# A change to a kernel

A Trainium2 kernel in Tile. Each change is traced through the code before it is run; then its result is given, and at the end why.

## The inputs

From the reference program:

~~~python
D_MODEL = 1024
BATCH = 1
SEQ = 2048
DEPTH = 1
GRID_W = 64
CTX_LEN = 256
POOL_WIDTH = 512
POOL_WINDOWS = (2, 4, 8, 16)
POOL_GROUPS = len(POOL_WINDOWS)
POOL_GROUP_DIM = POOL_WIDTH // POOL_GROUPS
MLSTM_HEADS = 4
QK_HEAD_DIM = 64
V_HEAD_DIM = 128
QK_WIDTH = MLSTM_HEADS * QK_HEAD_DIM
MLSTM_WIDTH = MLSTM_HEADS * V_HEAD_DIM
N_GATES = 4 * MLSTM_HEADS
MIX_WIDTH = POOL_WIDTH + MLSTM_WIDTH
IN_WIDTH = POOL_WIDTH + 2 * QK_WIDTH + 2 * MLSTM_WIDTH + N_GATES
CONV_W = 3
CHUNK = 64
D_FF = -(-8 * D_MODEL // (3 * 256)) * 256
EPS = 1e-6
kernel_name = 'hybrid_pool_mlstm_dit_block'
_drawn_inputs = setup_inputs
def setup_inputs(seed: int = 0) -> dict:
    key = jax.random.key(seed)
    ks = jax.random.split(key, 20)
    f32 = jnp.float32
    nrm = lambda k, shape, s: jax.random.normal(k, shape, f32) * s
    gate_i = nrm(ks[7], (DEPTH, 2 * MLSTM_HEADS), 0.1)
    gate_f = 3.0 + 3.0 * jax.random.uniform(ks[8], (DEPTH, 2 * MLSTM_HEADS), f32)
    return {
        'x': nrm(ks[0], (BATCH, SEQ, D_MODEL), 1.0),
        'c': nrm(ks[1], (BATCH, D_MODEL), 1.0),
        'ctx': nrm(ks[2], (BATCH, CTX_LEN, D_MODEL), 1.0),
        'c_ctx': nrm(ks[3], (D_MODEL,), 1.0),
        'w_ada': nrm(ks[4], (DEPTH, D_MODEL, 6 * D_MODEL), D_MODEL ** -0.5),
        'b_ada': nrm(ks[5], (DEPTH, 6 * D_MODEL), 0.02),
        'norm1': 1.0 + nrm(ks[6], (DEPTH, D_MODEL), 0.02),
        'w_in': nrm(ks[9], (DEPTH, D_MODEL, IN_WIDTH), D_MODEL ** -0.5),
        'conv_qk': nrm(ks[10], (DEPTH, CONV_W, 2 * QK_WIDTH), CONV_W ** -0.5),
        'gate_bias': jnp.concatenate([gate_i, gate_f], axis=-1),
        'pool_w': nrm(ks[11], (DEPTH, POOL_GROUPS, POOL_GROUP_DIM, POOL_GROUP_DIM), POOL_GROUP_DIM ** -0.5),
        'pool_scale': 1.0 + nrm(ks[12], (DEPTH, POOL_WIDTH), 0.02),
        'head_norm': 1.0 + nrm(ks[13], (DEPTH, MLSTM_WIDTH), 0.02),
        'w_out': nrm(ks[14], (DEPTH, MIX_WIDTH, D_MODEL), MIX_WIDTH ** -0.5),
        'norm2': 1.0 + nrm(ks[15], (DEPTH, D_MODEL), 0.02),
        'w_up': nrm(ks[16], (DEPTH, D_MODEL, 2 * D_FF), D_MODEL ** -0.5),
        'w_down': nrm(ks[17], (DEPTH, D_FF, D_MODEL), D_FF ** -0.5),
        'norm_f': 1.0 + nrm(ks[18], (D_MODEL,), 0.02),
    }
def setup_inputs(seed=0):
    import zlib
    import numpy as np
    out = dict(_drawn_inputs(seed))
    spreads = {}
    factors = {'ctx': 22.919,
     'c_ctx': 11.539,
     'norm1': 5.38,
     'pool_scale': 6.681,
     'head_norm': 64.0,
     'norm2': 14.811,
     'norm_f': 8.294}
    for name, (base, spread) in spreads.items():
        noise = np.random.default_rng([zlib.crc32(name.encode()), seed]).standard_normal(out[name].shape)
        drawn = base * np.exp(spread * noise) if base else spread * noise
        out[name] = __import__('jax').numpy.asarray(drawn.astype(out[name].dtype))
    for name, factor in factors.items():
        out[name] = (out[name] * factor).astype(out[name].dtype)
    return out
~~~

## The kernel

This version passes the check below. Parts that the changes do not touch are left out, as marked.

~~~python
from contextlib import ExitStack
import concourse.bass as bass
import concourse.tile as tile
from concourse import mybir
from concourse.masks import make_identity
from concourse._compat import with_exitstack
F32 = mybir.dt.float32
F32R = mybir.dt.float32r
BF16 = mybir.dt.bfloat16
AF = mybir.ActivationFunctionType
ALU = mybir.AluOpType
PSUM = bass.MemoryType.PSUM
DRAM = bass.MemoryType.DRAM
EPS = 1e-6
BIG = 1e30
@with_exitstack
def tile_hybrid_block(ctx: ExitStack, tc: tile.TileContext, x, c, cx, c_ctx, w_ada, b_ada, norm1, w_in, conv_qk,
                      gate_bias, pool_w, pool_scale, head_norm, w_out, norm2, w_up, w_down, norm_f, out):
    nc = tc.nc
    P = 128
    T, D = x.shape[1], x.shape[2]
    TC = cx.shape[1]
    KD = D // P
    NB = T // 512
    NCH = T // P
    NCC = TC // P
    DFF = w_down.shape[1]
    NF = DFF // P
# ... lines 29 to 32 left out
    O_Q, O_K, O_V, O_O, O_G = 512, 768, 1024, 1536, 2048
    def pool(name, bufs=1, side="left"):
        return tc.tile_pool(name=name, bufs=bufs, side=side, reuse_waits="tile")
    def psum(name, bufs):
        return tc.tile_pool(name=name, bufs=bufs, space=PSUM, reuse_waits="tile")
    def r32(ap):
        return ap.bitcast(F32)
    base = ctx.enter_context(tc.tile_pool(name="base", bufs=1))
    cst = ExitStack()
    const = cst.enter_context(tc.tile_pool(name="const", bufs=1))
    dram = ctx.enter_context(tc.tile_pool(name="dram", bufs=1, space=DRAM))
    ident = const.tile([P, P], F32, name="ident")
    make_identity(nc, ident)
    ones = const.tile([P, P], F32, name="ones")
    nc.vector.memset(ones, 1.0)
    nhalf = base.tile([P, 8], F32, name="nhalf")
    nc.vector.memset(nhalf, -0.5)
    NV = 48 + 8 + 8 + 4 + 4 + 12
    vecs = const.tile([P, NV], F32, name="vecs")
    C_BADA, C_N1, C_N2, C_PS, C_HN, C_CV = 0, 48, 56, 64, 68, 72
    gbias = const.tile([P, 16], F32, name="gbias")
    scv = const.tile([P, 2, KD], F32, name="scv")
    sc4 = const.tile([P, KD, 4], F32R, name="sc4")
    scz = const.tile([P, KD, 4], F32, name="scz")
# ... lines 57 to 62 left out
    gps = pfs.enter_context(psum("gps", 1))
    tp = p1.enter_context(psum("tp", 3))
# ... lines 65 to 67 left out
    crow = early.tile([16, P], F32, name="crow")
# ... lines 69 to 71 left out
    pv = gps.tile([P, 512], F32, name="gps")
# ... lines 73 to 78 left out
    def small_vectors():
        rows = early.tile([P, P], F32, name="rows")
        for o, n, src in ((C_BADA, 48, b_ada), (C_N1, 8, norm1), (C_N2, 8, norm2), (C_PS, 4, pool_scale),
                          (C_HN, 4, head_norm)):
            nc.scalar.dma_start(rows[o:o + n], src.rearrange("o (k p) -> (o k) p", p=P))
        nc.scalar.dma_start(rows[C_CV:C_CV + 12], conv_qk.rearrange("j (k p) -> (j k) p", p=P))
        nc.scalar.dma_start(gbias, gate_bias.to_broadcast([P, 16]))
        pv = gps.tile([P, 512], F32, name="gps")
        nc.tensor.transpose(out=pv[:, :NV], in_=rows[:NV, :], identity=ident[:NV, :NV])
        nc.vector.tensor_copy(vecs, pv[:, :NV])
    A1 = const.tile([P, 2, KD], F32, name="A1")
    B1 = const.tile([P, 2, KD], F32, name="B1")
    A2 = const.tile([P, KD], F32, name="A2")
    B2 = const.tile([P, KD], F32, name="B2")
    s_q = dram.tile([256, T], F32, name="s_q")
    s_k = dram.tile([256, T], F32, name="s_k")
    s_kc = dram.tile([256, TC], F32, name="s_kc")
    s_v = dram.tile([T, 516], F32, name="s_v")
    s_vc = dram.tile([TC, 516], F32, name="s_vc")
    s_so = dram.tile([512, T], F32, name="s_so")
    s_pm = dram.tile([512, T], F32, name="s_pm")
    s_R = dram.tile([NCH, 2, 4, P], F32, name="s_R")
    s_W = dram.tile([NCH, 2, 4, P], F32, name="s_W")
    s_x1 = dram.tile([T, D], F32, name="s_x1")
    s_ha = dram.tile([2, P, 7, 4, 512], F32, name="s_ha")
    s_hc = dram.tile([P, 3, 2, 4, 512], F32, name="s_hc")
    s_hb = dram.tile([2, P, 7, 4, 512], F32, name="s_hb")
    s_act = dram.tile([7, NF // 2, P, 2, 512], F32, name="s_act")
    s_t = dram.tile([7, NF // 2, P, 512], F32, name="s_t")
    s_g = dram.tile([4, D], F32, name="s_g")
    s_w = dram.tile([6, 4, 2, P, 512], F32, name="s_w")
    s_e = dram.tile([NCH // 2, P, 512], F32, name="s_e")
    tokq = const.tile([P, 3, 2, 4, NCH], F32, name="tokq")
    wkc = const.tile([P, 2, 4, NCC], F32, name="wkc")
    decx = const.tile([P, 4, NCH], F32, name="decx")
    decc = const.tile([P, 4, NCC], F32, name="decc")
    m_fin = const.tile([1, 8], F32, name="m_fin")
    def rstd_of(sp, ss, n, ncol, pfx):
        ms = sp.tile([P, ncol], F32, name=pfx + "ms")
        nc.vector.tensor_scalar(ms, ss, 1.0 / n, EPS, op0=ALU.mult, op1=ALU.add)
        rs = sp.tile([P, ncol], F32, name=pfx + "rs")
        nc.gpsimd.tensor_tensor(rs, ms, nhalf[:, :ncol], op=ALU.pow)
        return rs
    def split(src, hi, lo, eng_hi, eng_lo):
        if eng_hi is nc.scalar:
            nc.scalar.copy(hi, src)
        else:
            eng_hi.tensor_copy(hi, src)
        eng_lo.tensor_tensor(lo, src, r32(hi), op=ALU.subtract)
    def gate_chain(sp, psp, GI, GF, PP, nch, is_ctx):
        doff = PP // 2
        pi = psp.tile([P, 512], F32, name="gps")
        nc.tensor.transpose(out=pi[:PP, 0:P], in_=GI, identity=ident)
        nc.tensor.transpose(out=pi[:PP, P:2 * P], in_=GF, identity=ident)
        gi = sp.tile([PP, P], F32, name="gi")
        gf = sp.tile([PP, P], F32, name="gf")
        nc.vector.tensor_copy(gi, pi[:PP, 0:P])
        nc.vector.tensor_copy(gf, pi[:PP, P:2 * P])
        ab = sp.tile([PP, P], F32, name="ab")
        nc.scalar.activation(ab, gf, AF.Abs)
        nc.scalar.activation(ab, ab, AF.Exp, scale=-1.0)
        nc.scalar.activation(ab, ab, AF.Ln, bias=1.0)
        lf = sp.tile([PP, P], F32, name="lf")
        nc.vector.scalar_tensor_tensor(lf, gf, 0.0, ab, op0=ALU.min, op1=ALU.subtract)
        b = sp.tile([PP, P], F32, name="b")
        ml = sp.tile([PP, P], F32, name="ml")
# ... lines 145 to 150 left out
        lm = sp.tile([PP, 2], F32, name="lm")
# ... lines 152 to 157 left out
        pr = psp.tile([P, 512], F32, name="gps")
        nc.tensor.matmul(pr[0:1, 0:PP], lhsT=lm[:, 0:1], rhs=ident[:PP, :PP], start=True, stop=True)
        nc.tensor.matmul(pr[0:1, PP:2 * PP], lhsT=lm[:, 1:2], rhs=ident[:PP, :PP], start=True, stop=True)
        eb = sp.tile([1, 2, 4, nch + 1], F32, name="eb")
        em = sp.tile([1, 2, 4, nch + 1], F32, name="em")
# ... lines 163 to 173 left out
        ms = sp.tile([1, 2, 4, nch + 1], F32, name="mst")
# ... lines 175 to 179 left out
        rw = sp.tile([1, 3, PP], F32, name="rw")
# ... lines 181 to 189 left out
        pc = psp.tile([P, 512], F32, name="gps")
# ... lines 191 to 193 left out
        cols = sp.tile([PP, 2], F32, name="gcols")
# ... lines 195 to 201 left out
        m = sp.tile([PP, P], F32, name="m")
        nc.vector.scalar_tensor_tensor(m, b, cols[:, 0:1], ml, op0=ALU.add, op1=ALU.max)
        ci = sp.tile([PP, P], F32, name="ci")
        nc.vector.tensor_tensor(ci, gi, b, op=ALU.subtract)
        wk = sp.tile([PP, P], F32, name="wk")
        nc.scalar.activation(wk, ci, AF.Exp, bias=cols[:, 1:2])
        yield
        pt = psp.tile([P, 512], F32, name="gps")
# ... lines 210 to 215 left out
        R = sp.tile([PP, P], F32, name="R")
        nc.vector.tensor_tensor(R, b, m, op=ALU.subtract)
        W = sp.tile([PP, P], F32, name="W")
        nc.scalar.activation(W, R, AF.Exp, bias=cols[:, 0:1])
        gd = sp.tile([PP, P], F32, name="gd")
        nc.scalar.activation(gd, m, AF.Exp, scale=-1.0)
# ... lines 222 to 231 left out
    ORDER = [0, 1, 4, 3, 5, 2, 6]
    TH = T // 2
    small_done = []
    def load_rows(sm, xp, src, rows):
        xs = []
        ss = sm.tile([P, 2], F32, name="ss")
        for i, r in enumerate(rows):
            xt = xp.tile([P, D], F32, name="xt")
            nc.scalar.dma_start(xt, src[r * P:(r + 1) * P, :])
            jk = sm.tile([P, D], BF16, name="jk", bufs=1)
# ... lines 242 to 247 left out
    def turn(psp, name, xs, d0, d1, a, b):
        for k0 in range(0, KD, 2):
            pt = psp.tile([P, 512], F32, name=name)
# ... lines 251 to 264 left out
    def sums(hb, dst, engs, raw=False):
        v = [hb[:, i].rearrange("p k c -> p (k c)") for i in range(7)]
        for e, (o, x_, y_) in zip(engs, ((3, 5, 0), (4, 2, 3), (5, 2, 5), (6, 1, 4))):
            e.tensor_tensor(v[o], v[x_], v[y_], op=ALU.subtract)
        return nc.sync.dma_start(dst, (hb[:, 3:7] if raw else hb).rearrange("p b k c -> p (b k) c"))
    gat = const.tile([P, NCH, 16], F32, name="gat")
# ... lines 271 to 275 left out
    wvh = wvp.tile([P, KD, 2, 264], F32R, name="wvh")
    wvl = wvp.tile([P, KD, 2, 264], F32R, name="wvl")
    def v_mm(q, e, b, pv, ks):
        for k in ks:
            qh, ql = q(k, e)
            nc.tensor.matmul(pv[:, 0:264], lhsT=qh, rhs=wvh[:, k, b], start=(k == 0), stop=False)
            nc.tensor.matmul(pv[:, 0:264], lhsT=qh, rhs=wvl[:, k, b], start=False, stop=False)
            nc.tensor.matmul(pv[:, 0:264], lhsT=ql, rhs=wvh[:, k, b], start=False, stop=(k == KD - 1))
    def v_out(vst, b, pv, gdst):
        pvv = pv[:, 0:256].rearrange("p (h v) -> p h v", h=2)
        if b:
            nc.scalar.copy(vst[:, 2:4, 0:128], pvv)
        else:
            nc.vector.tensor_copy(vst[:, 0:2, 0:128], pvv)
        nc.vector.tensor_tensor(gdst[:, 8 * b:8 * b + 8], pv[:, 256:264], gbias[:, 8 * b:8 * b + 8], op=ALU.add)
    def v_store(dst, vst):
        nc.sync.dma_start(dst, vst.rearrange("p h v -> p (h v)"))
    def v_tile():
        vst = sm.tile([P, 4, 129], F32, name="vst", bufs=2)
        nc.gpsimd.memset(vst[:, :, 128:129], 1.0)
        return vst
    def v_chunk(q, e, gdst, dst):
        vst = v_tile()
        for b in range(2):
            pv = mm.tile([P, 512], F32, name="mm")
            v_mm(q, e, b, pv, range(KD))
            v_out(vst, b, pv, gdst)
        v_store(dst, vst)
    cgat = sm.tile([P, NCC, 16], F32, name="cgat", bufs=1)
    qc = [qp.tile([P, KD, 2, P], F32R, name=n) for n in ("qh", "ql")]
    hbc = qp.tile([P, 7, 4, P], F32, name="hb")
    hbs = hbc[:, 0:6:5], hbc[:, 1:3]
    pvs = [[mm.tile([P, 512], F32, name="mm") for b in range(2)] for i in range(NCC)]
    with pool("adap", 4, "right") as ap_:
        xc, turned = None, None
        for g in range(4):
            ks = range(2 * g, 2 * g + 2)
            pm = tp.tile([P, 512], F32, name="tp")[0:4, :]
            for k in range(KD):
                wt = ap_.tile([P, 512], F32, name="wada", bufs=12)
# ... lines 316 to 320 left out
                else:
                    wh = ap_.tile([P, 512], F32R, name="adh", bufs=6)
                    wl = ap_.tile([P, 512], F32R, name="adl", bufs=6)
# ... lines 324 to 326 left out
                if g == 0 and k == 1:
                    small_vectors()
                    wgs = sm.tile([P, KD, 2, 8], F32, name="wgs", bufs=1)
# ... lines 330 to 336 left out
            st = xp.tile([P, D], F32, name="xt")
# ... lines 338 to 340 left out
            mrow = ap_.tile([4, 512], F32, name="mrow", bufs=2)
            nc.scalar.copy(mrow, pm)
            pt = gps.tile([P, 512], F32, name="gps")
            for m in range(4):
                nc.tensor.transpose(out=pt[:, 4 * m:4 * m + 4], in_=mrow[:, m * P:(m + 1) * P], identity=ident[0:4, 0:4])
            mod = ap_.tile([P, 4, 4], F32, name="mod", bufs=2)
# ... lines 347 to 349 left out
            def col(o):
                return vecs[:, None, o + ks[0]:o + ks[1] + 1].to_broadcast([P, 2, 2])
# ... lines 352 to 369 left out
    def gates_to(g, GI, GF, nch, doff):
        for d in range(2):
            for G, o in ((GI, 0), (GF, 8)):
                nc.vector.tensor_copy(
                    G[:, d * doff:d * doff + 4 * nch].rearrange("p (h c) -> p h c", c=nch),
                    g[:, :, o + 4 * d:o + 4 * d + 4].rearrange("p c h -> p h c"))
# ... lines 376 to 378 left out
    BLK = {0: 0, 1: 1, 2: 5}
    def b_tile(j):
        n = {5: 2, 2: 5}.get(j, j)
        return (bpa if n < 3 else bpc if n == 5 else bpb).tile([P, 2, 4, 512], F32R, name=f"h{n}")
    def prep_pair(xs, p_):
        half, i = divmod(p_, 4)
        isl = slice(i * P, (i + 1) * P)
        hb = qp.tile([P, 7, 4, P], F32, name="hb")
        for _ in turn(tp, "tp", xs, hb[:, 0:6:5], hb[:, 1:3], A1[:, 0], B1[:, 0]):
            pass
        qs = [qp.tile([P, KD, 2, P], F32R, name=n) for n in ("qh", "ql")]
        at = {}
# ... lines 391 to 404 left out
        def q(k, e):
            hi, lo = at[k // 4, e]
            return hi[:, k % 4], lo[:, k % 4]
        return hb, q
    def conv_silu(y, pre, n, w, dst):
        nc.scalar.activation(y, pre[:, 1:n + 1], AF.Copy, scale=w[1])
        nc.vector.scalar_tensor_tensor(y, pre[:, 0:n], w[0], y, op0=ALU.mult, op1=ALU.add)
        nc.vector.scalar_tensor_tensor(y, pre[:, 2:n + 2], w[2], y, op0=ALU.mult, op1=ALU.add)
        nc.scalar.activation(dst, y, AF.Silu)
    def conv_w(i):
        return [vecs[:, C_CV + 4 * j + i:C_CV + 4 * j + i + 1] for j in range(3)]
    def pair_rows(p_):
        return 8 * (p_ // 4) + p_ % 4, 8 * (p_ // 4) + 4 + p_ % 4
    NP = NCH // 2
    with pool("ctxp", 1, "right") as cp:
        xs = load_rows(sm, xp, x, pair_rows(0))
        GI = cp.tile([P, 64], F32, name="cGI")
        GF = cp.tile([P, 64], F32, name="cGF")
# ... lines 423 to 428 left out
        for i in range(2):
            next(gates)
            st = rwp.tile([P, KD, P], F32, name="raw")
# ... lines 432 to 435 left out
            for kh in range(2):
                hi, lo = (vtp.tile([P, 4, P], F32R, name="vt") for _ in range(2))
                split(st[:, 4 * kh:4 * kh + 4], hi, lo, nc.scalar, nc.vector)
                ck.append((hi, lo))
            pk = mm.tile([P, 512], F32, name="mm")
# ... lines 441 to 446 left out
            pre = cp.tile([P, TC + 2], F32, name="cpre")
# ... lines 448 to 450 left out
            cy = cp.tile([P, TC], F32, name="cy")
            conv_silu(cy, pre, TC, conv_w(2 + i), cy)
            nc.scalar.dma_start(s_kc[i * P:(i + 1) * P, :], cy)
        for _ in gates:
            pass
    onr = const.tile([P, P], F32R, name="onr")
    nc.vector.tensor_copy(onr, ones)
    def ada_acc(seg, n, sp, bufs):
        cs = slice(seg * D + n * 512, seg * D + (n + 1) * 512)
        acc = sp.tile([P, 544], F32, name="adacc")[:, 0:512]
        for k in range(KD):
            wt = sp.tile([P, 512], F32, name="adaw", bufs=bufs)
# ... lines 463 to 468 left out
        ah, al = (sp.tile([P, 512], F32R, name="adaw", bufs=bufs) for _ in range(2))
        split(acc, ah, al, nc.scalar, nc.vector)
        def finish(psp, pname, **kw):
            row = sp.tile([P, 544], F32, name="adacc")[0:1, 0:512]
            nc.sync.dma_start(row, b_ada[:, cs])
            ps = psp.tile([P, 512], F32, name=pname, **kw)
            nc.tensor.matmul(ps, lhsT=onr, rhs=ah, start=True, stop=False)
            nc.tensor.matmul(ps, lhsT=onr, rhs=al, start=False, stop=True)
            nc.vector.tensor_tensor(row, ps[0:1, :], row, op=ALU.add)
            nc.sync.dma_start(s_g[seg - 2:seg - 1, n * 512:(n + 1) * 512], row)
        return finish
    bpc = pB.enter_context(pool("hBc", 1, "right"))
    def load_B(src, j, stp, name, bufs=3):
        t = b_tile(j)
        Btile[j] = t
        if name is None:
            with tc.issue_after(n_last.ins):
                for h in range(2):
                    nc.sync.dma_start(r32(t[:, h]), src[:, ORDER[j], h])
            return
        for k in range(4):
            st = stp.tile([P, 512], F32, name=name if isinstance(name, str) else name[k % 2], bufs=bufs)
            nc.scalar.dma_start(st, src[:, ORDER[j], k])
            split(st, t[:, 0, k], t[:, 1, k], nc.scalar, nc.vector)
    n_last = w_last
    for p_ in range(NP):
# ... lines 495 to 510 left out
    def operands(raws, wp, early=2, keep_=None, kept=None):
        SUMS = (4, 3, 5, 2)
        if kept is not None:
            def fetch(i):
                if i in SUMS:
                    ops = [wp[0].tile([P, 4, P], F32R, name=n, bufs=5) for n in ("wh", "wl")]
# ... lines 517 to 521 left out
                if i < early:
                    hi, lo = (vtp.tile([P, 4, P], F32R, name="vt") for _ in range(2))
                else:
                    hi = wp[0].tile([P, 4, P], F32R, name="wh", bufs=5)
                    lo = wp[0].tile([P, 4, P], F32R, name="wl", bufs=5)
# ... lines 527 to 531 left out
        def wsum(a, b, op):
            t = wp[0].tile([P, 4, P], F32, name="ws", bufs=3)
            nc.vector.tensor_tensor(t, a, b, op=op)
            return t
        def make(i):
# ... lines 537 to 542 left out
            if i < early:
                hi, lo = (vtp.tile([P, 4, P], F32R, name="vt") for _ in range(2))
            else:
                hi = wp[0].tile([P, 4, P], F32R, name="wh", bufs=5)
                lo = wp[0].tile([P, 4, P], F32R, name="wl", bufs=5)
# ... lines 548 to 554 left out
    def product(ps, A, B, first):
        ah, al = A
        for k in range(4):
            st, kw = first and k == 0, dict(skip_group_check=not first)
            nc.tensor.matmul(ps, lhsT=ah[:, k], rhs=B[:, 0, k], start=st, stop=False, **kw)
            nc.tensor.matmul(ps, lhsT=ah[:, k], rhs=B[:, 1, k], start=False, stop=False, **kw)
            mm_last[0] = nc.tensor.matmul(ps, lhsT=al[:, k], rhs=B[:, 0, k], start=False, stop=(k == 3), **kw)
            if k == 1 and hook[0]:
                hook[0]()
    def unit(A, psp, tmp, sink):
        pa = psp.tile([P, 512], F32, name="pa")
        pb = psp.tile([P, 512], F32, name="pb", bufs=1)
        pg = psp.tile([P, 512], F32, name="pg")
        B = Btile
        product(pa, A[0], B[0], True)
        p1_ = tmp.tile([P, 512], F32, name="p1")
# ... lines 571 to 576 left out
        u2 = tmp.tile([P, 512], F32, name="u2")
# ... lines 578 to 580 left out
        p5 = tmp.tile([P, 512], F32, name="p5")
# ... lines 582 to 593 left out
    def load_raws(srcs, other=None, kept=False):
        raws = []
        for src in srcs:
            if other is not None and raws:
                st = other.tile([P, KD, P], F32, name="rawx")
            else:
                st = rwp.tile([P, KD, P], F32, name="raw")
# ... lines 601 to 606 left out
    def run_units(units, psp, wp, tmp, fetch, bg=None):
        for n, (srcs, sink, after, w, half) in enumerate(units):
            if half:
                make = operands(load_raws(srcs, kept=True), [wp], kept=s_w[w])
            else:
                make = operands(load_raws(srcs), [wp], keep_=s_w[w])
            A = {}
            for j, i in enumerate(ORDER):
                A[i] = make(i)
                if n == 0 and Btile[j] is None:
                    fetch(j)
            for j, _ in enumerate(unit(A, psp, tmp, sink)):
                if bg and (n, j) in bg:
                    bg.pop((n, j))()
            after()
    pf = ExitStack()
    wp = pf.enter_context(pool("wp", 1))
    tmp = pf.enter_context(pool("tmp", 1))
    p1.close()
    p1 = ExitStack()
    pu_ = p1.enter_context(psum("pup", 2))
    tpp = ExitStack()
    tp = tpp.enter_context(psum("tp1", 2))
    edge = const.tile([P, 4, 2], F32, name="edge")
    def in_cols(c0):
        return [w_in[:, c0 + r * P:c0 + (r + 1) * P] for r in range(2)]
    def conv_unit(bp, half, i0):
        pre = [bp.tile([P, TH + 3], F32, name=f"pre{r}") for r in range(2)]
        for r in range(2):
            if half == 0:
                nc.gpsimd.memset(pre[r][:, 1:2], 0.0)
            else:
                nc.gpsimd.tensor_copy(pre[r][:, 0:2], edge[:, i0 + r])
                nc.gpsimd.memset(pre[r][:, TH + 2:TH + 3], 0.0)
        def sink(r, n, ps, sb):
            o = pre[r][:, 2 + n * 512:2 + (n + 1) * 512]
            if sb is None:
                nc.scalar.copy(o, ps)
            else:
                nc.vector.tensor_tensor(o, ps, sb, op=ALU.add)
        def after():
            for r in (0, 1):
                i = i0 + r
                rows = (s_q, s_k)[i // 2][i % 2 * P:(i % 2 + 1) * P]
                y = bp.tile([P, TH + 1], F32, name="y", bufs=2)
                if half == 0:
                    nc.gpsimd.tensor_copy(edge[:, i], pre[r][:, TH:TH + 2])
                    n, o, t0 = TH - 1, 1, 0
                else:
                    n, o, t0 = TH + 1, 0, TH - 1
                conv_silu(y[:, :n], pre[r][:, o:], n, conv_w(i), y[:, :n])
                nc.sync.dma_start(rows[:, t0:t0 + n], y[:, :n])
        return in_cols(O_Q + i0 * P), sink, after, i0 // 2, half
    def pool_units(bp):
        for _ in range(3):
            bp.tile([P, 512], F32, name="pd", bufs=3)
        icnt = bp.tile([P, 4, 2, 8], F32, name="icnt")
# ... lines 664 to 669 left out
        pw = bp.tile([P, 4, P], F32, name="pw")
        nc.sync.dma_start(pw, pool_w.rearrange("g c d -> c g d"))
        pu = [bp.tile([P, 8, 80], F32, name=f"pu{i}") for i in range(2)]
# ... lines 673 to 675 left out
        def pool_mm(g, b, d):
            pq = tp.tile([P, 512], F32, name="tp")
            nc.tensor.matmul(pq, lhsT=pw[:, g], rhs=d, start=True, stop=True)
            nc.scalar.activation(d, pq, AF.Copy, scale=vecs[:, C_PS + g:C_PS + g + 1])
            nc.scalar.dma_start(s_pm[g * P:(g + 1) * P, b * 512:(b + 1) * 512], d)
        def sink_of(g0, half):
            def sink(r, n, ps, sb):
# ... lines 683 to 694 left out
                for l in range(g + 1):
                    s = 1 << l
                    nxt = bp.tile([P, 8, 80], F32, name="pacc", bufs=2)
# ... lines 698 to 701 left out
                d = bp.tile([P, 512], F32, name="pd", bufs=3)
# ... lines 703 to 708 left out
                nc.vector.scalar_tensor_tensor(dv, cur[:, :, 8 - hw:72 - hw], 1.0 / (2 * hw), uu, op0=ALU.mult,
                                               op1=ALU.subtract)
                todo.append((g, b, d))
            return sink
        def after():
            pass
        def flush():
            while todo:
                pool_mm(*todo.pop(0))
        return lambda half: [(in_cols(0), sink_of(0, half), after, 2, half),
                             (in_cols(256), sink_of(2, half), flush if half else after, 3, half)]
    last_act, copies = [None], []
    def o_unit(tmp, half, i0):
        def sink(r, n, ps, so):
            b, i = 2 * half + n, i0 + r
            if so is None:
                so = tmp.tile([P, 512], F32, name="p1")
            else:
                nc.vector.tensor_tensor(so, ps, so, op=ALU.add)
                ps = so
            last_act[0] = nc.scalar.activation(so, ps, AF.Sigmoid)
            nc.scalar.dma_start(s_so[i * P:(i + 1) * P, b * 512:(b + 1) * 512], so)
        return in_cols(O_O + i0 * P), sink, lambda: None, 4 + i0 // 2, half
    for half in range(2):
        if half:
            Btile = [None] * 7
        def fetch(j):
            if ORDER[j] < 3:
                load_B(s_hc, j, None, None)
            else:
                load_B(s_ha[half], j, wp, "hst")
        if half == 0:
            padr = ExitStack()
            adr = padr.enter_context(pool("adr2", 1))
            fins = []
            def acc(seg, n):
                return lambda: fins.append(ada_acc(seg, n, adr, 5))
            def fin():
                fins.pop()(tp, "tp")
            with pool("cvp", 1) as bp:
                run_units([conv_unit(bp, half, i0) for i0 in (2, 0)], pu_, wp, tmp, fetch, {(1, 0): acc(3, 0)})
            with pool("gp", 1) as gp:
                GI = gp.tile([P, P], F32, name="GI")
                GF = gp.tile([P, P], F32, name="GF")
# ... lines 753 to 757 left out
                nc.gpsimd.affine_select(out=mask[:, 1], in_=mask[:, 1], pattern=[[-1, P]], compare_op=ALU.is_ge, fill=-BIG, base=0,
                                        channel_multiplier=1)
                gates = gate_chain(gp, gps, GI, GF, P, NCH, False)
                step = lambda: next(gates, None)
                run_units([o_unit(tmp, half, i0) for i0 in (0, 2)], pu_, wp, tmp, fetch,
                          {(0, 0): step, (0, 2): fin, (0, 3): acc(3, 1), (0, 4): step, (1, 0): step, (1, 2): fin,
                           (1, 3): acc(4, 0), (1, 4): step})
            plp = ExitStack()
            plu = pool_units(plp.enter_context(pool("plp", 1)))
            run_units(plu(0), pu_, wp, tmp, fetch, {(0, 3): fin, (0, 4): acc(4, 1), (1, 5): fin})
        else:
            run_units(plu(1), pu_, wp, tmp, fetch, {(0, 3): acc(2, 0), (1, 3): fin, (1, 4): acc(2, 1)})
            plp.close()
            rxp = pf.enter_context(pool("rx", 1, "right"))
            with pool("cvp", 1) as bp:
                run_units([conv_unit(bp, half, i0) for i0 in (2, 0)], pu_, wp, tmp, fetch, {(0, 3): fin})
            padr.close()
    tpp.close()
    def dma_kv(kp, sk, sv, cc, bufs, vp=None):
        kT = kp.tile([P, 2, P], F32, name="kT", bufs=bufs)
        nc.sync.dma_start(kT, sk[:, cc * P:(cc + 1) * P].rearrange("(t p) c -> p t c", p=P))
        vt = vp.tile([P, 4, 129], F32, name="vta", bufs=2) if vp else vtp.tile([P, 4, 129], F32, name="vt")
        nc.sync.dma_start(vt.rearrange("p h v -> p (h v)"), sv[cc * P:(cc + 1) * P, :])
        return kT, vt
    pst = p1.enter_context(psum("pst", 1))
    pj = ExitStack()
    kvp = pj.enter_context(pool("kvp", 1))
    SC = kvp.tile([P, NCC, 4, 129], F32, name="SC")
    bp = pj.enter_context(pool("pja", 1))
    tmps = (tmp, bp)
    seq = [(True, cc) for cc in range(NCC)] + [(False, cc) for i in range(NCH // 2) for cc in (i, NCH - 1 - i)]
    todo_kv, loaded = list(seq), []
    def load_ahead():
        if todo_kv:
            is_ctx, cc = todo_kv.pop(0)
            src = (s_kc, s_vc) if is_ctx else (s_k, s_v)
            kp = bp if not is_ctx and len(todo_kv) < 12 and len(todo_kv) % 4 < 2 else kvp
            loaded.append(dma_kv(kp, *src, cc, 2, kvp if is_ctx or cc in (0, NCH - 1) else None))
    for _ in range(2):
# ... lines 797 to 800 left out
    uns = [o_unit(tmps[u], 1, 2 * u) for u in range(2)]
    makes = [operands(load_raws(u[0], o, True), [wp], early=0, kept=s_w[u[3]]) for u, o in zip(uns, (None, rxp))]
    As = [{}, {}]
    steps = [unit(As[u], pu_, tmps[u], uns[u][1]) for u in range(2)]
    TA, TB = (0, 1, 2, 3, 13, 14, 15), (4, 5, 6, 9, 10, 11, 12)
    sta = bpa.tile([P, 7, 4, 129], F32, name="h0")
    stb = bpa.tile([P, 7, 4, 129], F32, name="h1")
    misc = bpc.tile([P, 4096], F32, name="h5")
    stc = misc[:, 0:1032].rearrange("p (c h v) -> p c h v", c=2, h=4)
    qbd = [misc[:, 1032 + 512 * i:1544 + 512 * i].rearrange("p (t h c) -> p t h c", t=2, h=2) for i in range(2)]
    hms = [misc[:, 2056 + 512 * i:2568 + 512 * i].rearrange("p (h v) -> p h v", h=4) for i in range(3)]
    def ST(k):
        return sta[:, TA.index(k)] if k in TA else stb[:, TB.index(k)] if k in TB else stc[:, k - 7]
    n_kw = [0]
    def delta_a(kT, wk, is_ctx):
        pk = pu_.tile([P, 512], F32, name="pb", bufs=1) if n_kw[0] % 2 else gps.tile([P, 512], F32, name="gps")
        for p_ in range(2):
            nc.tensor.transpose(out=pk[:, p_ * P:(p_ + 1) * P], in_=kT[:, p_, :], identity=ident)
        n_kw[0] += 1
        kw = (kvp if is_ctx or n_kw[0] % 2 else bp).tile([P, 4, 2, 64], F32, name="kw")
        nc.vector.tensor_tensor(kw, pk[:, 0:256].rearrange("p (h d) -> p h d", h=4)[:, :, None, :].to_broadcast([P, 4, 2, 64]),
                                wk.rearrange("p d h -> p h d")[:, :, :, None].to_broadcast([P, 4, 2, 64]), op=ALU.mult)
        return kw
    def delta_b(kw, vt, dsts):
        for p_ in range(2):
            pd = pst.tile([P, 512], F32, name="pd", bufs=2)
            for hh in range(2):
                h = 2 * p_ + hh
                nc.tensor.matmul(pd[:, hh * 129:hh * 129 + 129], lhsT=kw[:, h].rearrange("p d c -> p (d c)"),
                                 rhs=vt[:, h, :], start=True, stop=True)
            for d in range(2):
                if dsts[d] is not None:
                    o = dsts[d][:, 2 * p_:2 * p_ + 2, :].rearrange("p h v -> p (h v)")
                    copies.append(nc.scalar.copy(o, pd[d * 64:d * 64 + 64, 0:258]))
    def scan_step(k):
        a, b = ST(k), ST(k + 1)
        for h in range(4):
            nc.vector.scalar_tensor_tensor(b[:, h], a[:, h], decx[:, h, k:k + 1], b[:, h], op0=ALU.mult, op1=ALU.add)
    wot = [None] * 4
    def load_wo(j, wop=None):
# ... lines 841 to 843 left out
        g1r = wop.tile([P, 2, 512], F32, name="big")[:, 0] if wop else bp.tile([P, 512], F32, name="g1r")
        nc.scalar.dma_start(g1r, s_g[0:1, ns].to_broadcast([P, 512]))
        for kk in range(4):
            k = 4 * kh + kk
            if wop:
                if kk % 2 == 0:
                    st2 = wop.tile([P, 2, 512], F32, name="big")
                    nc.scalar.dma_start(st2, w_out[k * P:(k + 2) * P, ns].rearrange("(e p) c -> p e c", e=2))
                st = st2[:, kk % 2]
            else:
                st = bp.tile([P, 512], F32, name="wos", bufs=2)
# ... lines 855 to 861 left out
    def ctx_scan():
        for k in range(1, NCC):
            o = ST(0) if k == NCC - 1 else SC[:, k]
            for h in range(4):
                nc.vector.scalar_tensor_tensor(o[:, h], SC[:, k - 1, h], decc[:, h, k:k + 1], SC[:, k, h],
                                               op0=ALU.mult, op1=ALU.add)
# ... lines 868 to 910 left out
    pms = ExitStack()
    pma = pms.enter_context(psum("pma", 1))
    pmb = pms.enter_context(tc.tile_pool(name="pmb", bufs=2, space=PSUM, side="right", reuse_waits="tile"))
    p2s = ExitStack()
    po = p2s.enter_context(psum("po", 1))
    pqp = p2s.enter_context(psum("pq", 1))
    n_pm = [0]
    class Banks:
        def tile(self, shape, dt, name):
            n_pm[0] += 1
            return (pma if n_pm[0] % 3 == 0 else pmb).tile(shape, dt, name=name)
    pmp = Banks()
    ml_last = [None, None]
    def ml_a(n, cc):
        csl = slice(cc * P, (cc + 1) * P)
        kT, vt = dma_kv(m2, s_k, s_v, cc, 2)
        qb = qbd[n % 2]
        qd = ld2.tile([P, 4, P], F32, name="qd")
        sq_ = s_q[:, csl]
        for hh in range(2):
            hs = slice(hh * 64, hh * 64 + 64)
            nc.sync.dma_start(qb[hs, :, hh, :], sq_.rearrange("(a b p) c -> b p a c", a=2, b=2)[hh])
            nc.sync.dma_start(qd[hs], sq_.rearrange("(h p) c -> p h c", p=64))
        X = rwp.tile([P, 2, 4, P], F32, name="raw")
        nc.sync.dma_start(X.rearrange("p d h j -> p (d h j)"),
                          s_R[cc:cc + 1].rearrange("o d h j -> o (d h j)").to_broadcast([P, 8 * P]))
        wb = ld2.tile([P, 4, P], F32, name="wb")
        for d in range(2):
            ml_last[0] = nc.sync.dma_start(wb[d * 64:d * 64 + 64].rearrange("p h j -> p (h j)"),
                              s_W[cc, d:d + 1].rearrange("o h j -> o (h j)").to_broadcast([64, 4 * P]))
        pqk = pqp.tile([P, 512], F32, name="pqk")
        for p_ in range(2):
            nc.tensor.matmul(pqk[:, p_ * 256:(p_ + 1) * 256], lhsT=kT[:, p_, :],
                             rhs=qb[:, p_].rearrange("p h c -> p (h c)"), start=True, stop=True)
        nc.gpsimd.tensor_tensor(X, X, mask[:, :, None, :].to_broadcast([P, 2, 4, P]), op=ALU.add)
        nc.gpsimd.tensor_tensor(wb, wb, qd, op=ALU.mult)
        with tc.issue_after(last_act[0].ins), tc.issue_after((copies[-1] if n else last_act[0]).ins):
            for d in range(2):
                for h in range(4):
                    nc.scalar.activation(X[:, d, h, :], X[:, d, h, :], AF.Exp, bias=tokq[:, 0, d, h, cc:cc + 1])
        Xd = X.rearrange("p d h j -> p d (h j)")
        ml_last[1] = nc.vector.tensor_tensor(Xd, Xd, pqk[:, None, :].to_broadcast([P, 2, 512]), op=ALU.mult)
        return X, wb, vt
    def ml_b(n, cc, ops):
        X, wb, vt = ops
        hm = hms[n % 3]
        hf = m2.tile([P, 4, P], F32, name="hf", bufs=1)
        rr = m2.tile([P, 2, 4], F32, name="rr")
        pt = po.tile([P, 4, 512], F32, name="po")
        def o_of(d, h):
            return pt[:, 2 * d + h // 2, h % 2 * 129:h % 2 * 129 + 129]
        for d in range(2):
            for h in range(4):
                nc.tensor.matmul(o_of(d, h), lhsT=X[:, d, h, :], rhs=vt[:, h, :], start=(h % 2 == 0), stop=False,
                                 skip_group_check=True)
        for h in range(4):
            for d in range(2):
                ds_ = slice(d * 64, d * 64 + 64)
                sk = cc if d == 0 else NCH - 1 - cc
                nc.tensor.matmul(o_of(d, h), lhsT=wb[ds_, h, :], rhs=ST(sk)[ds_, h, :], start=False, stop=True,
                                 skip_group_check=True)
        hv = pt[:, :, 0:258].rearrange("p b (h v) -> p b h v", h=2)
        rv = rr.rearrange("p d (a b) -> p (d a) b", b=2)
        gv = tokq[:, 2, :, :, cc].rearrange("p d (a b) -> p (d a) b", b=2)
        nc.vector.scalar_tensor_tensor(rv, hv[:, :, :, 128], -1.0, gv, op0=ALU.mult, op1=ALU.max)
        nc.vector.tensor_tensor(rv, hv[:, :, :, 128], rv, op=ALU.max)
        nc.vector.reciprocal(rr, rr)
        s4 = m2.tile([P, 4], F32, name="s4")
        for h in range(4):
            p_, hh = divmod(h, 2)
            nc.scalar.activation(hf[:, h, :], hv[:, p_, hh, 0:128], AF.Copy, scale=rr[:, 0, h:h + 1])
            nc.vector.scalar_tensor_tensor(hm[:, h, :], hv[:, 2 + p_, hh, 0:128], rr[:, 1, h:h + 1], hf[:, h, :],
                                           op0=ALU.mult, op1=ALU.add)
            nc.scalar.activation(hf[:, h, :], hm[:, h, :], AF.Square, accum_out=s4[:, h:h + 1])
        rs = rstd_of(m2, s4, P, 4, "h")
        nc.vector.tensor_tensor(hm, hm, rs[:, :, None].to_broadcast([P, 4, P]), op=ALU.mult)
        return hm
    def prep(cc, hm):
        csl = slice(cc * P, (cc + 1) * P)
        so = ld2.tile([P, 4, P], F32, name="so")
        with tc.issue_after(copies[-4].ins):
            nc.scalar.dma_start(so, s_so[:, csl].rearrange("(h p) c -> p h c", p=P))
        pm = ld2.tile([P, 4, P], F32, name="pmx")
        with tc.issue_after(copies[-4].ins):
            nc.scalar.dma_start(pm, s_pm[:, csl].rearrange("(h p) c -> p h c", p=P))
        xt = xl.tile([P, D], F32, name="big")
        with tc.issue_after(copies[-4].ins):
            nc.scalar.dma_start(xt, x[csl, :])
        mh = wk2.tile([P, 8, P], F32R, name="mh")
        mlo = wk2.tile([P, 8, P], F32R, name="mlo")
        split(pm, mh[:, 0:4], mlo[:, 0:4], nc.scalar, nc.vector if cc == order[0] else nc.gpsimd)
        ptr = pmp.tile([P, 512], F32, name="pm")
        for h in range(4):
# ... lines 1004 to 1009 left out
    def proj(n_, cc, ops, norm):
        xt, mh, mlo = ops
        csl = slice(cc * P, (cc + 1) * P)
        for n in range(2):
            ns = slice(n * 512, (n + 1) * 512)
            pt = pmp.tile([P, 512], F32, name="pm")
# ... lines 1016 to 1024 left out
        s1 = wk2.tile([P, 1], F32, name="s1")
        jk = wk2.tile([P, D], BF16, name="jk", bufs=1)
        nc.scalar.activation(jk, xt, AF.Square, accum_out=s1)
        rs1 = rstd_of(wk2, s1, D, 1, "x")
        xs = xt if n_ < NCH - 1 else rwp.tile([P, D], F32, name="raw")
# ... lines 1030 to 1032 left out
    def second_norm(pair, xs):
        hb = wk2.tile([P, 7, 4, P], F32, name="hb", bufs=1)
        yield from turn(pmp, "pm", xs, hb[:, 0:6:5], hb[:, 1:3], A2, B2)
        half, i = divmod(pair, 4)
        sums(hb, s_hb[half].rearrange("p b k c -> p (b k) c")[:, :, i * P:(i + 1) * P], [nc.vector] * 4)
        yield
    def up_cols(f):
        return [w_up[:, o + f * P:o + (f + 1) * P] for o in (0, DFF)]
    order = [NCH // 2 - 1 - i for i in range(NCH // 2)] + [NCH - 1 - i for i in range(NCH // 2)]
    A_, H_, M_, X_ = {0: ml_a(0, order[0])}, {}, {}, {}
    for t in range(NCH + 2):
# ... lines 1044 to 1052 left out
        for _ in norm:
            pass
        if t < NCH:
            H_[t] = ml_b(t, order[t], A_.pop(t))
        if t < NCH // 2 - 1:
            scan_step(NCH // 2 + t)
# ... lines 1059 to 1061 left out
        if 0 <= m < NCH:
            M_[m] = prep(order[m], H_.pop(m))
        if t == NCH - 4:
            Btile = [None] * 7
            load_B(s_hb[0], 0, ld2, "hst", 2)
        if t in (NCH - 1, NCH):
            load_B(s_hb[0], t - NCH + 2, ld2, ("qd", "wb"), 2)
        if t == NCH:
            up_wp = [None]
            up0 = operands(load_raws(up_cols(0)), up_wp)
            A0 = {i: up0(i) for i in ORDER[:2]}
    p2.close()
    p2s.close()
    def last_norm(pair, xs):
        half, i = divmod(pair, 4)
        yield
        d0 = last_x[0].rearrange("p (e k c) -> p e k c", e=2, k=4)
        d1 = xl.tile([P, 2, 4, P], F32, name="big")
        with tc.issue_after(mm_last[0].ins):
            for _ in turn(pmp, "pm", xs, d0, d1, A2, B2):
                pass
        dst = s_hb[half][:, :, :, i * P:(i + 1) * P]
        def diff(a, b):
            t = adr.tile([P, 4, P], F32, name="adaw", bufs=4)
            nc.vector.tensor_tensor(t, a, b, op=ALU.subtract)
            return t
        t1 = diff(d0[:, 1], d0[:, 0])
        t2 = diff(d1[:, 1], t1)
        for b, t in ((0, d0[:, 0]), (1, d1[:, 0]), (2, d1[:, 1]), (3, t1), (4, t2), (5, diff(d1[:, 1], d0[:, 1])),
                     (6, diff(d1[:, 0], t2))):
            nc.sync.dma_start(dst[:, b], t)
        yield
    NM = NF // 2
    with ExitStack() as pr:
        wp = pr.enter_context(pool("m_w", 1))
        up_wp[0] = wp
        fin = None
        tmp = pr.enter_context(pool("m_a", 1))
        adr = pr.enter_context(pool("m_ad", 1))
        pup = pr.enter_context(psum("pup2", 2))
        def store(i, m, half, src):
            (nc.scalar if half and m == NM - 1 else nc.sync).dma_start(s_act[i, m, :, half], src)
        def small(a, b, op):
            t = adr.tile([P, 512], F32, name="adaw", bufs=4)
            nc.vector.tensor_tensor(t, a, b, op=op)
            return t
        def act_sums(m, half, A11, A21, A12, A22):
            store(0, m, half, A11)
            store(1, m, half, A12)
            store(6, m, half, A22)
            s1 = small(A21, A22, ALU.add)
            store(3, m, half, s1)
            s2 = small(s1, A11, ALU.subtract)
            store(4, m, half, s2)
            store(5, m, half, small(A11, A21, ALU.subtract))
            store(2, m, half, small(A12, s2, ALU.subtract))
        def w_sums(m):
            w1, w2 = (xl.tile([P, D], F32, name="big") for _ in range(2))
# ... lines 1120 to 1123 left out
            for n in (lo, hi):
                g2r = adr.tile([P, 544], F32, name="adacc")[:, 0:512]
# ... lines 1126 to 1137 left out
        for half in range(2):
# ... lines 1139 to 1141 left out
            for ff in range(NF):
# ... lines 1143 to 1146 left out
                A = A0 if first else {}
# ... lines 1148 to 1152 left out
                g = [tmp.tile([P, 512], F32, name=f"g{n}", bufs=2) for n in range(2)]
                a1 = tmp.tile([P, 512], F32, name="a1")
                def sink(r, n, ps, sb):
                    if r == 0:
                        nc.vector.tensor_tensor(g[n], ps, sb, op=ALU.add)
                        nc.scalar.activation(g[n], g[n], AF.Silu)
                        if n == 1:
                            nc.vector.tensor_tensor(g[1], g[1], a1, op=ALU.mult)
                    elif n == 1:
                        nc.vector.tensor_tensor(a1, ps, sb, op=ALU.add)
                    else:
                        nc.vector.tensor_tensor(g[0], g[0], ps, op=ALU.mult)
# ... lines 1165 to 1182 left out
    with ExitStack() as pr:
# ... lines 1184 to 1188 left out
        def a_load(i, m):
            t = rap.tile([P, 2, 512], F32, name="ra", bufs=6)
            nc.sync.dma_start(t, s_act[i, m])
            return t
        def w_load(i, m):
            t = rap.tile([P, 512], F32, name="rwt", bufs=5)
            nc.sync.dma_start(t, s_t[i, m])
            return t
        def op_split(src):
            t = opp.tile([P, 2, 512], F32R, name="op", bufs=8)
            split(src, t[:, 0], t[:, 1], nc.scalar, nc.vector)
            return t
        def w_split(src):
            t = opp.tile([P, 2, 512], F32R, name="ow", bufs=NM + 2)
            split(src, t[:, 0], t[:, 1], nc.scalar, nc.vector)
            return t
        def mac(ps, A, W, q, start, stop):
            ts_ = slice(q * P, (q + 1) * P)
            nc.tensor.matmul(ps, lhsT=A[:, 0, ts_], rhs=W[:, 0], start=start, stop=False)
            nc.tensor.matmul(ps, lhsT=A[:, 0, ts_], rhs=W[:, 1], start=False, stop=False)
            nc.tensor.matmul(ps, lhsT=A[:, 1, ts_], rhs=W[:, 0], start=False, stop=stop)
# ... lines 1210 to 1212 left out
        O = [acp.tile([P, 2, D], F32, name=f"o{u}") for u in range(4)]
        nfr = acp.tile([P, D], F32, name="nfr")
        sqe = acp.tile([P, 8], F32, name="sqe")
        sqo = acp.tile([P, 8], F32, name="sqo")
        def half_rows():
            return acp.tile([P, 2, 512], F32, name="hr", bufs=6)
        def x1_rows(u, odd, cols):
            xt = half_rows()
            nc.sync.dma_start(xt, x1v[:, 2 * u:2 * u + 2, odd, cols])
            return xt
        def square(src, dst):
            jk = acp.tile([P, 512], BF16, name="fjk")
            nc.scalar.activation(jk, src, AF.Square, accum_out=dst)
        rows = {}
        def prepare(i):
            for u in range(4):
                c_ = lo if i == 1 else hi
                rows[u] = x1_rows(u, 0, c_)
                nc.gpsimd.tensor_tensor(rows[u], rows[u], O[u][:, :, c_], op=ALU.add)
        def residual(c_):
            for u in range(4):
                xt = x1_rows(u, 1, c_)
                nc.gpsimd.tensor_tensor(O[u][:, :, c_], O[u][:, :, c_], xt, op=ALU.add)
        def put(i, p_, ps):
# ... lines 1237 to 1258 left out
            else:
                o = O[u][:, j]
                nc.vector.tensor_tensor(ol, ps, ol, op=ALU.add)
                s1 = acp.tile([P, 2], F32, name="fs1", bufs=2)
# ... lines 1263 to 1268 left out
        def even_done(i, u):
# ... lines 1270 to 1278 left out
            s2 = acp.tile([P, 2], F32, name="fs2", bufs=2)
# ... lines 1280 to 1288 left out
        def one(i):
            ps = [pdn.tile([P, 512], F32, name="pdn") for _ in range(8)]
# ... lines 1291 to 1304 left out
        def last(i):
            ps = [pdn.tile([P, 512], F32, name="pdn") for _ in range(8)]
            W, late = [], []
            def a_half(m, r):
                t = rap.tile([P, 2, 512], F32, name="ra", bufs=6)[:, 0]
                nc.sync.dma_start(t, s_act[i, m, :, r])
                return op_split(t)
# ... lines 1312 to 1335 left out
_INS = ['x', 'c', 'ctx', 'c_ctx', 'w_ada', 'b_ada', 'norm1', 'w_in', 'conv_qk', 'gate_bias', 'pool_w', 'pool_scale',
        'head_norm', 'w_out', 'norm2', 'w_up', 'w_down', 'norm_f']
_OUTS = [((1, 2048, 1024), 'float32')]
def kernel(**inputs):
# ... lines 1340 to 1346 left out
    for name in _INS:
        a = _np.ascontiguousarray(inputs[name])
        arrays[f"in_{name}_dram"] = a
        args.append(nc.dram_tensor(f"in_{name}_dram", a.shape, _mybir.dt.from_np(a.dtype), kind="ExternalInput").ap())
    for i, (shape, dtype) in enumerate(_OUTS):
        dt = _mybir.dt.from_np(_np.dtype(dtype))
        args.append(nc.dram_tensor(f"out_{i}_dram", shape, dt, kind="ExternalOutput").ap())
# ... lines 1354 to 1356 left out
    got = tuple(r.results[0][f"out_{i}_dram"] for i in range(len(_OUTS)))
    return got[0]
~~~

## The check

Each version is built for the chip and then run in the instruction-level simulator with its race detector on. The run must end, and the outputs must be finite and agree with the reference within bounds. A version can fail by a data race, a semaphore race, a deadlock, NaN or inf, wrong values, a read of memory that it has not written, or a refusal by the build. The simulator fills memory that was never written with NaN and refuses most reads of bytes that still belong to an earlier tile. Tile gives a tile its slot at its first write; tiles of one tag take their slots in the order in which the code first writes them, while other ready work may be reordered; a deadlock over slots is found when the kernel is built.

## Change 1, to the kernel above

~~~diff
--- before.py
+++ after.py
@@ -914,11 +914,12 @@
     p2s = ExitStack()
     po = p2s.enter_context(psum("po", 1))
     pqp = p2s.enter_context(psum("pq", 1))
-    n_pm = [0]
+    pmc = p2s.enter_context(psum("pmc", 1))
+    n_pm, pm_of = [0], [(pma, pmb, pmc, pmb)]
     class Banks:
         def tile(self, shape, dt, name):
             n_pm[0] += 1
-            return (pma if n_pm[0] % 3 == 0 else pmb).tile(shape, dt, name=name)
+            return pm_of[0][n_pm[0] % len(pm_of[0])].tile(shape, dt, name=name)
     pmp = Banks()
     ml_last = [None, None]
     def ml_a(n, cc):
@@ -956,30 +957,30 @@
         hm = hms[n % 3]
         hf = m2.tile([P, 4, P], F32, name="hf", bufs=1)
         rr = m2.tile([P, 2, 4], F32, name="rr")
-        pt = po.tile([P, 4, 512], F32, name="po")
+        pt = po.tile([P, 3, 512], F32, name="po")
         def o_of(d, h):
-            return pt[:, 2 * d + h // 2, h % 2 * 129:h % 2 * 129 + 129]
+            b, e = (d, h) if h < 3 else (2, d)
+            return pt[:, b, e * 129:e * 129 + 129]
         for d in range(2):
             for h in range(4):
-                nc.tensor.matmul(o_of(d, h), lhsT=X[:, d, h, :], rhs=vt[:, h, :], start=(h % 2 == 0), stop=False,
-                                 skip_group_check=True)
-        for h in range(4):
-            for d in range(2):
-                ds_ = slice(d * 64, d * 64 + 64)
-                sk = cc if d == 0 else NCH - 1 - cc
-                nc.tensor.matmul(o_of(d, h), lhsT=wb[ds_, h, :], rhs=ST(sk)[ds_, h, :], start=False, stop=True,
-                                 skip_group_check=True)
-        hv = pt[:, :, 0:258].rearrange("p b (h v) -> p b h v", h=2)
-        rv = rr.rearrange("p d (a b) -> p (d a) b", b=2)
-        gv = tokq[:, 2, :, :, cc].rearrange("p d (a b) -> p (d a) b", b=2)
-        nc.vector.scalar_tensor_tensor(rv, hv[:, :, :, 128], -1.0, gv, op0=ALU.mult, op1=ALU.max)
-        nc.vector.tensor_tensor(rv, hv[:, :, :, 128], rv, op=ALU.max)
+                nc.tensor.matmul(o_of(d, h), lhsT=X[:, d, h, :], rhs=vt[:, h, :], start=(h == 0 or (h == 3 and d == 0)),
+                                 stop=False, skip_group_check=True)
+        for d, h in ((0, 0), (1, 0), (0, 1), (1, 1), (0, 3), (1, 2), (0, 2), (1, 3)):
+            ds_ = slice(d * 64, d * 64 + 64)
+            sk = cc if d == 0 else NCH - 1 - cc
+            nc.tensor.matmul(o_of(d, h), lhsT=wb[ds_, h, :], rhs=ST(sk)[ds_, h, :], start=False, stop=True,
+                             skip_group_check=True)
+        hv = pt[:, :, 0:387].rearrange("p b (h v) -> p b h v", h=3)
+        gv = tokq[:, 2, :, :, cc]
+        for dv, rv, gv_ in ((hv[:, 0:2, :, 128], rr[:, :, 0:3], gv[:, :, 0:3]),
+                            (hv[:, 2, 0:2, 128], rr[:, :, 3], gv[:, :, 3])):
+            nc.vector.scalar_tensor_tensor(rv, dv, -1.0, gv_, op0=ALU.mult, op1=ALU.max)
+            nc.vector.tensor_tensor(rv, dv, rv, op=ALU.max)
         nc.vector.reciprocal(rr, rr)
         s4 = m2.tile([P, 4], F32, name="s4")
         for h in range(4):
-            p_, hh = divmod(h, 2)
-            nc.scalar.activation(hf[:, h, :], hv[:, p_, hh, 0:128], AF.Copy, scale=rr[:, 0, h:h + 1])
-            nc.vector.scalar_tensor_tensor(hm[:, h, :], hv[:, 2 + p_, hh, 0:128], rr[:, 1, h:h + 1], hf[:, h, :],
+            nc.scalar.activation(hf[:, h, :], o_of(0, h)[:, 0:128], AF.Copy, scale=rr[:, 0, h:h + 1])
+            nc.vector.scalar_tensor_tensor(hm[:, h, :], o_of(1, h)[:, 0:128], rr[:, 1, h:h + 1], hf[:, h, :],
                                            op0=ALU.mult, op1=ALU.add)
             nc.scalar.activation(hf[:, h, :], hm[:, h, :], AF.Square, accum_out=s4[:, h:h + 1])
         rs = rstd_of(m2, s4, P, 4, "h")
@@ -1072,6 +1073,7 @@
             A0 = {i: up0(i) for i in ORDER[:2]}
     p2.close()
     p2s.close()
+    pm_of[0] = (pma, pmb, pmb)
     def last_norm(pair, xs):
         half, i = divmod(pair, 4)
         yield
~~~

### Trace

1. The hunks, in order.
- Hunk 1: a new PSUM pool `pmc` (bufs 1) inside `p2s`; `Banks.tile` picks from `(pma, pmb, pmc, pmb)` by `n_pm % 4`; tag "pm".
- Hunk 2a: `pt` in `po` shrinks from 4 banks to 3; `o_of` puts (d, h<3) in bank d, slot h, and (d, 3) in bank 2, slot d.
- Hunk 2b: new `start` rule for the X matmuls; new order for the `wb` matmuls.
- Hunk 2c: `hv` spans 387 columns; `rr` is written in two pieces; the head loop reads through `o_of`.
- Hunk 3: after `p2s.close()`, `pm_of[0] = (pma, pmb, pmb)`.

2. PSUM space. Before: pma 1 + pmb 2 + po 4 + pq 1 = 8 banks. After: 1 + 2 + 3 + 1 + 1 = 8. The total is unchanged, and `pmc` closes with `p2s`, before `pup2` opens.

3. Rotation. With length 4, counts 1, 2, 3, 4 give index 1, 2, 3, 0: pmb, pmc, pmb, pma. That is four slots over four consecutive tiles, where the old code had three over three, so with length 4 no tile waits on a nearer predecessor than before. After hunk 3, index 0 gives pma and 1, 2 give pmb, equal to `pma if n % 3 == 0 else pmb`. Can a generator allocate from `pmc` after it closes? `pm_of[0]` is read at each `tile` call and is replaced on the line after `p2s.close()`; `last_norm` runs later. The bodies of `turn`, `prep` and `proj` are partly left out; their printed PSUM allocations in this phase all go through `pmp`.

4. Layout. Bank 0: (0,0) columns 0:129, (0,1) 129:258, (0,2) 258:387. Bank 1: the same for d = 1. Bank 2: (0,3) 0:129, (1,3) 129:258. The largest end is 387 ≤ 512, so every output stays in one bank, and the eight regions are disjoint.

5. Start flags of the first loop. The order is (0,0) start, bank 0; (0,1), (0,2) no start; (0,3) start, bank 2; (1,0) start, bank 1; (1,1), (1,2) no start; (1,3) no start, bank 2. The Trainium skill, "PSUM — Partial Sum Buffer", states that a first matmul clears the written-bits of its whole bank on the quadrants it writes, and that a later one overwrites where the bit is clear. `lhsT=X[:, d, h, :]` has 128 columns, so all four quadrants are cleared. Each bank gets one start, on its first matmul; (1,3) finds columns 129:258 clear and overwrites stale data of the previous trip. The second loop then adds onto set bits in all eight regions, each (d, h) listed once. The sums come out as before on the first trip and on every later one.

6. Readers. `hv[:, 0:2, :, 128]` is columns 128, 257, 386 of banks 0 and 1, shape [P, 2, 3], index (d, h), matching `rr[:, :, 0:3]` and `gv[:, :, 0:3]`. `hv[:, 2, 0:2, 128]` is columns 128 and 257 of bank 2, that is (0,3) and (1,3), matching `rr[:, :, 3]` of shape [P, 2]. Columns 258:387 of bank 2 are never written; the view `hv` covers them, but the slice `0:2` excludes them from the read. All eight `rr` entries are written before `reciprocal(rr, rr)`. Each VectorE instruction has one PSUM tensor input (`dv`), with `gv_` or `rv` in SBUF starting at partition 0. No illegal operand and no unwritten read appears.

7. ScalarE and VectorE on one bank. For h < 3, ScalarE reads bank 0 and VectorE bank 1. For h = 3 both read bank 2, which is new. VectorE's `scalar_tensor_tensor` takes `hf[:, 3, :]`, written by that ScalarE Copy, so it starts after the Copy completes. The Copy takes `scale=rr[:, 0, 3:4]`, which follows the reciprocal and so all VectorE reads of the denominators. Both same-bank pairs are ordered by data.

8. Second loop: row tiles. `lhsT=wb[ds_, h, :]` and `rhs=ST(sk)[ds_, h, :]` with `ds_` = 0:64 for d = 0 and 64:128 for d = 1 have K = 64, so d picks the row tile. The old layout `2 * d + h // 2` gave rows 0:64 banks 0 and 1, and rows 64:128 banks 2 and 3; no bank saw both row tiles. The new sequence, as (row tile, bank):
- 1: (0,0) rows 0:64, bank 0
- 2: (1,0) rows 64:128, bank 1
- 3: (0,1) rows 0:64, bank 0
- 4: (1,1) rows 64:128, bank 1
- 5: (0,3) rows 0:64, bank 2
- 6: (1,2) rows 64:128, bank 1
- 7: (0,2) rows 0:64, bank 0
- 8: (1,3) rows 64:128, bank 2

Matmuls 5 and 8 write bank 2 from different row tiles, on all 128 partitions, columns 0:129 and 129:258.

9. Is matmul 8 ordered after the end of matmul 5? The same PSUM page states that different row tiles cannot access one bank at the same time, that software must synchronise them, and that disjoint columns of a bank do not help. No semaphore wait is added between 5 and 8: both are TensorE writes to one tile `pt`, so only the queue order joins them. The Trainium skill, "TensorE: Matmul & The Clock Gate", states that matmuls start and end in program order, and also that matmuls on different row groups run concurrently, starting a few nanoseconds apart. In-order ending means 5 ends before 8 ends; it does not mean 5 ends before 8 starts.

10. Do matmuls 6 and 7 close the gap? Matmul 7 shares rows 0:64 with 5 and matmul 8 comes after 7 in the queue, so the streaming of 5 has likely passed before 8 streams. That is a timing argument: back-to-back matmuls overlap drain with fill, so the start of 7 is not stated to be the completion of the PSUM writes of 5. No wait turns the spacing into a happens-before edge. The pair stays without synchronisation on every call of `ml_b`, first at t = 0, chunk `order[0]` = 7.

11. Weighing. Space, rotation, flags, shapes and the cross-engine reads all close. One item stays open: two writes into bank 2 from row tiles 0:64 and 64:128, separated only by two queued matmuls. The doubt is whether the spacing through matmul 7 counts as an order; if it does, the values are right and the version passes. On the printed lines nothing synchronises the pair, so the forecast is a PSUM bank conflict, met in the first `ml_b`, with a refusal at build for the same pair as the lesser alternative.

Verdict before the run: it fails with a data race (chance of passing: 36 in 100).

### Result

The version failed with a data race.

~~~text
PsumBankConflict: PSUM bank conflict (core 0): PE WRITE(po_5252) and the earlier PE WRITE(po_5252) both use PSUM bank 3, partitions 0-31, and nothing orders them: the earlier instruction is PE instruction #2309 and engine PE is only synchronized with PE instructions through #2294. PSUM collision: two Tensor Engine matmuls from different row tiles (stationary operands at SBUF partitions 0 and 64, tiling mode 64x128) write the same PSUM bank quadrant (partitions 0-127 and 0-127) without ordering. The PE array runs different row tiles of one tiling mode concurrently; on trn2 this is NRT error 1004 (PSUM_COLLISION) at 4 or more fp32 columns per matmul and silently wrong sums at 1-2 columns.
Prior Instruction I-5265 :  PE Matmult out=[dt.float32@po_5252_set+1024:[[1536, 128], [1, 129]]] in=[dt.float32@h5_4459_set+387:[[4096, 64], [1, 129]], dt.float32@wb_5186_set+384:[[512, 64], [1, 128]]] start_tensor_calc=False stop_tensor_calc=True tile_size=(64, 128) tile_position=(0, 0) 
Current Instruction I-5268 :  PE Matmult out=[dt.float32@po_5252_set+1153:[[1536, 128], [1, 129]]] in=[dt.float32@h5_4459_set+263047:[[4096, 64], [1, 129]], dt.float32@wb_5186_set+33152:[[512, 64], [1, 128]]] start_tensor_calc=False stop_tensor_calc=True tile_size=(64, 128) tile_position=(64, 0)  update:S[PE_49]+=8
~~~

## Trying a fix

Steps 8 and 9 found it: I-5265 (row tile 0, `po_5252+1024`) is matmul 5, I-5268 (row tile 64, `+1153`) matmul 8. Bank 2 of `pt` needs one row tile: head 3 over 128 rows, with `wb` zero-padded in the seemingly free tail of `misc`.

~~~diff
--- before.py
+++ after.py
@@ -923,4 +923,6 @@
     pmp = Banks()
     ml_last = [None, None]
+    w3 = misc[:, 3592:3848].rearrange("p (d c) -> p d c", d=2)
+    nc.vector.memset(w3, 0.0)
     def ml_a(n, cc):
         csl = slice(cc * P, (cc + 1) * P)
@@ -963,8 +965,15 @@
             return pt[:, b, e * 129:e * 129 + 129]
         for d in range(2):
+            ds_ = slice(d * 64, d * 64 + 64)
+            nc.vector.tensor_copy(w3[ds_, d, :], wb[ds_, 3, :])
+        for d in range(2):
             for h in range(4):
                 nc.tensor.matmul(o_of(d, h), lhsT=X[:, d, h, :], rhs=vt[:, h, :], start=(h == 0 or (h == 3 and d == 0)),
                                  stop=False, skip_group_check=True)
-        for d, h in ((0, 0), (1, 0), (0, 1), (1, 1), (0, 3), (1, 2), (0, 2), (1, 3)):
+        for d in range(2):
+            sk = cc if d == 0 else NCH - 1 - cc
+            nc.tensor.matmul(o_of(d, 3), lhsT=w3[:, d, :], rhs=ST(sk)[:, 3, :], start=False, stop=True,
+                             skip_group_check=True)
+        for d, h in ((0, 0), (1, 0), (0, 1), (1, 1), (0, 2), (1, 2)):
             ds_ = slice(d * 64, d * 64 + 64)
             sk = cc if d == 0 else NCH - 1 - cc
~~~

Bank 2 now receives only 128-row matmuls, bank 0 only rows 0:64 and bank 1 only rows 64:128 of the second loop. Zero rows cancel the other direction, provided that half of `ST(sk)` is written and finite; `scan_step` writes all partitions. The 256 columns fit between 3592 and 4096 of `misc`, after its last printed view. The main risk is a left-out use of those columns or a scheduling effect of the new copies. Chance of passing: 84 in 100.

The patched version passed the check.

The run confirms that bank 2 written only over 128 rows passes, with correct values; the patched version was not run on a chip. The patch cures the fault and keeps `pmc` and three banks. Each call now makes head 3's two matmuls of the second loop wait for VectorE copies into the single `w3`. The free tail of `misc` was a guess at left-out lines, as was the written other half of `ST(sk)`.

## Why change 1 failed

The deciding rule stands in the message and in the Trainium skill, "PSUM — Partial Sum Buffer": different row tiles may not access one bank together, and software must synchronise them. Before the change each d owned two banks of `pt`, which kept the row tiles apart without a wait.

On a chip, that page reports error 1004 for overlapping writes of 4 or more fp32 columns, and these have 129; whether this spaced pair overlaps in time is not run.

The trace in hindsight. Step 8 found the pair and step 9 decided the case. The result settles the doubt of steps 10 and 11: the checker does not count spacing through matmul 7 as an order, and no refusal by the build came first. Step 2's bank total and step 3's allocations rested partly on left-out lines; the patched version keeps them, with the start flags of step 5 and the reads of steps 6 and 7, and passed. Of step 5, the second loop's two sums for head 3 now come from 128-row matmuls instead.

To carry over. When a change repacks matmul outputs into fewer PSUM banks, list for each bank the start partition of every `lhsT` that is narrower than 128 partitions. Writes from two row tiles of one tiling mode into the same quadrants of one bank need synchronisation; disjoint columns do not provide it, and neither did the two row-tiled matmuls queued between them here.
